# A change to a kernel

A Trainium2 kernel in Tile. Each change is traced through the code before it is run; then its result is given, and at the end why.

## The inputs

From the reference program:

~~~python
D_MODEL = 1024
BATCH = 1
SEQ = 512
DEPTH = 1
HG_HEADS = 8
HG_DK = 128
HG_DV = D_MODEL // HG_HEADS
HG_CHUNK = 64
RET_HEADS = 8
RET_DV = D_MODEL // RET_HEADS
RET_DK = RET_DV // 2
RET_CHUNK = 128
ROPE_BASE = 10000.0
EPS = 1e-6
HG_Q = HG_HEADS * HG_DK
HG_V = HG_HEADS * HG_DV
RET_Q = RET_HEADS * RET_DK
RET_V = RET_HEADS * RET_DV
SPLITS = [HG_Q, HG_Q, HG_V, HG_V, RET_Q, RET_Q, RET_V, RET_V, D_MODEL, D_MODEL]
D_IN = sum(SPLITS)
DEPTH_2 = 2
N_A_LAYERS = DEPTH_2 // 2
N_B_LAYERS = DEPTH_2 - N_A_LAYERS
CONV_WIDTH = 31
HEAD_DIM = 64
N_HEADS = D_MODEL // HEAD_DIM
N_KV_HEADS = N_HEADS // 4
GROUP = N_HEADS // N_KV_HEADS
WINDOW = 128
BLOCK = 128
N_BUCKETS = 32
MAX_DISTANCE = 128
D_FF = -(-8 * D_MODEL // (3 * 256)) * 256
NEG_INF = -1e30
_drawn_inputs = setup_inputs
def setup_inputs(seed=0):
    out = dict(first_inputs(seed))
    for name, value in second_inputs(seed + 1).items():
        if name != "x":
            out[name + "_2"] = value
    return out
def setup_inputs(seed=0):
    import zlib
    import numpy as np
    out = dict(_drawn_inputs(seed))
    spreads = {}
    factors = {'norm_g': 3.268,
     'b_ada': 3.12,
     'hg_lb_logits': 7.003,
     'hg_norm_g': 8.0,
     'ret_norm_g': 8.0,
     'conv_b_pw1_2': 3.627,
     'conv_ln_b_2': 3.868,
     'norm_kv_2': 4.274,
     'sinks_2': 8.0}
    for name, (base, spread) in spreads.items():
        noise = np.random.default_rng([zlib.crc32(name.encode()), seed]).standard_normal(out[name].shape)
        drawn = base * np.exp(spread * noise) if base else spread * noise
        out[name] = __import__('jax').numpy.asarray(drawn.astype(out[name].dtype))
    for name, factor in factors.items():
        out[name] = (out[name] * factor).astype(out[name].dtype)
    return out
~~~

## The kernel

This version passes the check below. Parts that the changes do not touch are left out, as marked.

~~~python
from contextlib import ExitStack
import numpy as np
import concourse.bass as bass
import concourse.tile as tile
from concourse import mybir
from concourse._compat import with_exitstack
F32 = mybir.dt.float32
F32R = mybir.dt.float32r
U8 = mybir.dt.uint8
AF = mybir.ActivationFunctionType
ALU = mybir.AluOpType
AX = mybir.AxisListType
PSUM = bass.MemoryType.PSUM
DRAM = bass.MemoryType.DRAM
P = 128
S = 512
D = 1024
NT = S // P
KD = D // P
EPS = 1e-6
NEG = -1e30
DFF = 2816
KF = DFF // P
TAPS = 31
AHEAD = 300
ON_VECTOR = (1, 2, 4)
ON_POOL = (0, 3)
SHARED = {4: 24}
HG_RATE = 0.5
RET_RATE = 0.6
BKT = 384
def _constants():
# ... lines 33 to 45 left out
    c["cs"] = np.stack([np.tile(np.cos(ang).astype(f32), (4, 1)),
                        np.tile(np.sin(ang).astype(f32), (4, 1))], 1)
# ... lines 48 to 66 left out
def block_kernel(ctx: ExitStack, tc, a, out):
    nc = tc.nc
    sb = ctx.enter_context(tc.tile_pool(name="sb", bufs=1))
    psp = ctx.enter_context(tc.tile_pool(name="psp", bufs=1, space=PSUM))
    drp = ctx.enter_context(tc.tile_pool(name="drp", bufs=1, space=DRAM))
    V, A, G, T = nc.vector, nc.scalar, nc.gpsimd, nc.tensor
    mult, add, sub = ALU.mult, ALU.add, ALU.subtract
    ctx.enter_context(tc.manual_schedule(engines={mybir.EngineType.PE}))
    def const(name, shape, dt=F32):
        return sb.tile(shape, dt, name=name, tag=name)
    def big(name, dt=F32, shape=None):
        return sb.tile(shape or [P, 4096], dt, name=name, tag="big", bufs=7)
    def scr(name, shape=(P, 512), dt=F32):
        return sb.tile(list(shape), dt, name=name, tag="scr", bufs=7)
    def mid(name, shape=(P, 1024), dt=F32):
        return sb.tile(list(shape), dt, name=name, tag="mid", bufs=6)
    def small(name, n, dt=F32):
        return sb.tile([P, n], dt, name=name, tag="small", bufs=24)
    def mm_ps(name="mm"):
        return psp.tile([P, 512], F32, name=name, tag="mm", bufs=4)
    def aux_ps(name="aux"):
        return psp.tile([P, 512], F32, name=name, tag="aux", bufs=4)
    w_in, w_out = a["w_in"][0], a["w_out"][0]
    w_pw1, w_pw2 = a["conv_w_pw1_2"][0], a["conv_w_pw2_2"][0]
    w_kv, w_q, w_o = a["w_kv_2"], a["w_q_2"][0], a["w_o_2"][0]
    plan = []
    def plan_fm(w, c0):
        plan.append((w, 0, KD, [(c0, P)], None))
    def plan_pair(w, cols, perm):
        for k0 in range(0, KD, 4):
            plan.append((w, k0, 4, cols, perm))
    def plan_tm(w, nk, c0, n=512, k_off=0):
        ch = 1024 // n
        for k0 in range(0, nk, ch):
            plan.append((w, k_off + k0, min(ch, nk - k0), [(c0, n)], None))
    def perm_rot():
        def src(z):
            return lambda t: t.rearrange("p k (h z i) -> p k h z i", h=4, z=2)[:, :, :, z, :]
        def dst(z):
            return lambda t: t.rearrange("p k (z h i) -> p k z h i", h=4, z=2)[:, :, z, :, :]
        return [(src(z), dst(z)) for z in range(2)]
    def perm_q():
        def src(z):
            return lambda t: t.rearrange("p k (z i e) -> p k z i e", z=2, i=2)[:, :, z, :, :]
        def dst(z):
            return lambda t: t.rearrange("p k (i z e) -> p k i z e", z=2, i=2)[:, :, :, z, :]
        return [(src(z), dst(z)) for z in range(2)]
    FF = (8, 7, 7)
    plan_tm(w_in, KD, 2 * D)
    plan_tm(w_in, KD, 2 * D + 512)
    for g in range(4):
        for c0 in (D, D + P, 0, P):
# ... lines 119 to 122 left out
    for c0 in (5 * D, 3 * D, 7 * D, 6 * D, 8 * D):
        for cg in range(2):
            plan_tm(w_in, KD, c0 + cg * 512)
    for cg in range(2):
        plan_tm(w_out, KD, cg * 512)
    for i in range(KD):
        plan_fm(w_pw1, i * P)
        plan_fm(w_pw1, D + i * P)
    for _ in range(2):
        for cg in range(2):
            plan_tm(w_pw2, KD, cg * 512)
    def plan_ffn(l):
        base = 0
        for half in FF:
            for m in range(base, base + half):
                plan_fm(a["ffn_w_up_2"][l], m * P)
                plan_fm(a["ffn_w_up_2"][l], DFF + m * P)
            for cg in range(2):
                plan_tm(a["ffn_w_down_2"][l], half, cg * 512, k_off=base)
            base += half
    plan_ffn(0)
    plan_fm(w_kv, 0)
    plan_fm(w_kv, P)
    plan_tm(w_kv, KD, 256, 256)
    for tt in range(2):
        for ip in range(2):
            plan_pair(w_q, [(tt * 512 + ip * 128, 128), (tt * 512 + ip * 128 + 256, 128)], perm_q())
    for tt in range(2):
        for cg in range(2):
            plan_tm(w_o, 4, cg * 512, k_off=4 * tt)
    plan_ffn(1)
    def load_w(w, k0, nk, cols):
        n = sum(c for _, c in cols)
        w32 = sb.tile([P, nk, n], F32, name="w32", tag="w32", bufs=3)
        wv = w[k0 * P:(k0 + nk) * P, :].rearrange("(k p) n -> p k n", p=P)
        o = 0
        for c0, c in cols:
            nc.sync.dma_start(out=w32[:, :, o:o + c], in_=wv[:, :, c0:c0 + c])
            o += c
        return w32
    def split_w(w32, perm):
        nk, n = w32.shape[1], w32.shape[2]
        hi = sb.tile([P, nk, n], F32R, name="whi", tag="whi", bufs=3)
        lo = sb.tile([P, nk, n], F32R, name="wlo", tag="wlo", bufs=3)
        with tc.high_priority(offset=AHEAD):
            for src, dst in perm or [(lambda t: t, lambda t: t)]:
                A.activation(out=dst(hi), in_=src(w32), func=AF.Copy)
                V.tensor_tensor(out=dst(lo), in0=src(w32), in1=dst(hi).bitcast(F32), op=sub)
        return hi, lo
# ... lines 172 to 174 left out
    def load_next():
        raw.append(load_w(*plan[len(raw)][:-1]))
    def split_next():
        if len(raw) == len(loaded):
            load_next()
        loaded.append(split_w(raw[len(loaded)], plan[len(loaded)][-1]))
    def take(w, k0, c0):
        i = taken[0]
        taken[0] += 1
        while len(loaded) < min(len(plan), i + 1 + ahead[0]):
            split_next()
        p = plan[i]
        assert p[1] == k0 and p[3][0][0] == c0 and p[0].tensor.name == w.tensor.name and p[0].offset == w.offset, (i, p, k0, c0)
        return loaded[i]
    def mm3(ps, lh, ll, rh, rl, start, stop):
        T.matmul(ps, lhsT=lh, rhs=rh, start=start, stop=False)
        T.matmul(ps, lhsT=lh, rhs=rl, start=False, stop=False)
        T.matmul(ps, lhsT=ll, rhs=rh, start=False, stop=stop)
    def fm_seq(w, tiles, xT, first=0, hook=None):
        xh, xl = xT
        ws, pss = [], []
        for c0, _ in tiles[:first]:
            ws.append(take(w, 0, c0))
            pss.append(mm_ps("fm"))
        for half in range(2):
            for i in range(first):
                hs = slice(half * 256, half * 256 + 256)
                for k in range(KD):
                    mm3(pss[i][:, hs], ws[i][0][:, k, :], ws[i][1][:, k, :], xh[:, k, hs], xl[:, k, hs],
                        k == 0, k == KD - 1)
                if half:
                    tiles[i][1](pss[i])
                if hook:
                    hook(half, i)
                yield
        for c0, evac in tiles[first:]:
            wh, wl = take(w, 0, c0)
            ps = mm_ps("fm")
            for k in range(KD):
                mm3(ps, wh[:, k, :], wl[:, k, :], xh[:, k, :], xl[:, k, :], k == 0, k == KD - 1)
                if k % 2 and k < KD - 1:
                    yield
            evac(ps)
            yield
    def fm_pair(w, c0, xT, evac):
        xh, xl = xT
        ps = [mm_ps(f"pair{m}") for m in range(2)]
# ... lines 222 to 233 left out
    def tm_seq(w, nk, c0, xT, evac, n=512, k_off=0, tail=1, hook=None, toks=range(NT)):
        xh, xl = xT
        ch = 1024 // n
        chunks = [(k0, min(ch, nk - k0)) for k0 in range(0, nk, ch)]
        ps = {t: mm_ps(f"tm{t}") for t in toks}
        def one(t, k0, k, wt):
            ts = slice(t * P, (t + 1) * P)
            mm3(ps[t][:, :n], xh[:, k0 + k, ts], xl[:, k0 + k, ts], wt[0][:, k, :], wt[1][:, k, :],
                k0 + k == 0, k0 + k == nk - 1)
        for k0, kk in chunks[:-tail]:
            wt = take(w, k_off + k0, c0)
            for k in range(kk):
                for t in toks:
                    one(t, k0, k, wt)
                    if t == 1:
                        yield
                yield
        wts = [take(w, k_off + k0, c0) for k0, _ in chunks[-tail:]]
        for t in toks:
            for (k0, kk), wt in zip(chunks[-tail:], wts):
                for k in range(kk):
                    one(t, k0, k, wt)
            evac(t, ps[t][:, :n])
            if hook:
                hook(t)
            yield
    side = []
    due = [0.0]
    def step():
        while side:
            try:
                next(side[0])
                return
            except StopIteration:
                side.pop(0)
    def go(gen, rate=0.0):
        for _ in gen:
            due[0] += rate
            while due[0] >= 1.0:
                due[0] -= 1.0
                step()
    def drain():
        while side:
            step()
    def rstd_of(ss, n, scale, name):
        r = small(name, n)
        V.tensor_scalar(out=r, in0=ss, scalar1=scale, scalar2=EPS, op0=mult, op1=add)
        G.tensor_tensor(out=r, in0=r, in1=mhalf[:, :n], op=ALU.pow)
        return r
    def sum_sq(x_t, name, parts=1):
        ss = small(name, parts)
        n = D // parts
        for i in range(parts):
            junk = scr("junk") if parts > 1 else mid("junk")
            A.activation(out=junk, in_=x_t[:, i * n:(i + 1) * n], func=AF.Square, accum_out=ss[:, i:i + 1])
        return ss
    def new_T(name):
        return big(name + "h", F32R, [P, KD, S]), big(name + "l", F32R, [P, KD, S])
    def transpose_t(src, t, dst):
        h, l = dst
        for q in range(2):
            ps = aux_ps("tr")
            for k in range(4):
                T.transpose(ps[:, k * P:(k + 1) * P], src[:, (4 * q + k) * P:(4 * q + k + 1) * P], ident)
            p3 = ps.rearrange("p (k q) -> p k q", k=4)
            hv, lv = h[:, 4 * q:4 * q + 4, t * P:(t + 1) * P], l[:, 4 * q:4 * q + 4, t * P:(t + 1) * P]
            A.activation(out=hv, in_=p3, func=AF.Copy)
            V.tensor_tensor(out=lv, in0=p3, in1=hv.bitcast(F32), op=sub)
    def transpose_k(src, k, evac):
        ps = aux_ps("tr")
        for t in range(NT):
            T.transpose(ps[:, t * P:(t + 1) * P], src[:, t, k * P:(k + 1) * P], ident)
        evac(k, ps)
    def split_plain(dst):
        h, l = dst
        def evac(k, ps):
            A.activation(out=h[:, k, :], in_=ps, func=AF.Copy)
            V.tensor_tensor(out=l[:, k, :], in0=ps, in1=h[:, k, :].bitcast(F32), op=sub)
        return evac
    def bcast_row(name, ap, n=D):
        t = sb.tile([P, n], F32, name=name, tag="row", bufs=3)
        nc.sync.dma_start(out=t, in_=bass.AP(tensor=ap.tensor, offset=ap.offset, ap=[[0, P], [1, n]]))
        return t
# ... lines 317 to 320 left out
    def ada_load(cols):
        w = big("wad", shape=[P, 8, 512])
        n = 512 // len(cols)
        for k0 in range(0, 8, 4):
            for i, c0 in enumerate(cols):
                nc.sync.dma_start(out=w[:, k0:k0 + 4, i * n:(i + 1) * n], in_=wa[:, k0:k0 + 4, c0:c0 + n])
        return w
    NF = KD // 2
# ... lines 329 to 341 left out
    mhalf = const("mhalf", [P, 32])
# ... lines 343 to 354 left out
        def finish():
            pv = aux_ps("pv")
            T.transpose(pv[:, :n], vrow[:n], ident[:n, :n])
            V.tensor_copy(vcol, pv[:, :n])
        return finish
    def col(name, i=0):
        return vecs[name][:, i:i + 1]
# ... lines 362 to 365 left out
    A.activation(out=sgc, in_=cT, func=AF.Sigmoid)
    V.tensor_tensor(out=cT, in0=cT, in1=sgc, op=mult)
# ... lines 368 to 381 left out
    V.tensor_scalar(out=bcol[:, 1, :], in0=bcol[:, 1, :], scalar1=1.0, scalar2=None, op0=add)
    hT = new_T("hT")
    vh = big("vh", shape=[P, NT, D])
    def evac_v(dst, cg):
        def ev(t, ps):
            A.activation(out=dst[:, t, cg * 512:(cg + 1) * 512], in_=ps, func=AF.Copy)
        return ev
    def ada_pe(w):
        pt = aux_ps("adat")
        for g in range(4):
            T.matmul(pt[g * 32:(g + 1) * 32, :], lhsT=cpad[:, g, :], rhs=w[:, 4 + g, :], start=True, stop=True)
        return pt
    def ada_dve(w, on_act=False):
        sv = scr("ada")
        if on_act:
            A.activation(out=sv, in_=w[:, 0, :], func=AF.Copy, scale=cT[:, 0:1])
        else:
            V.tensor_scalar(out=sv, in0=w[:, 0, :], scalar1=cT[:, 0:1], scalar2=None, op0=mult)
        for k in range(1, 4):
            V.scalar_tensor_tensor(out=sv, in0=w[:, k, :], scalar=cT[:, k:k + 1], in1=sv, op0=mult, op1=add)
        return sv
    def ada_join(pt, sv):
        V.tensor_tensor(out=sv, in0=pt, in1=sv, op=add)
        return sv
    trs, cps = {}, {}
    def h_transposes(fp):
        for k in (2 * fp, 2 * fp + 1):
            transpose_k(xn, k, lambda k, ps: trs.update({k: ps}))
    def columns(fp, part):
        ps = cps[fp] = aux_ps("adap")
        for j in range(4):
            T.matmul(ps[:, j:j + 1], lhsT=part[:, j * P:(j + 1) * P], rhs=ones[:, 0:1], start=True, stop=True)
    def scale_shift(fp):
        o = 2 * fp
        sv = scol[:, :, o:o + 2]
        V.tensor_tensor(out=sv, in0=cps[fp][:, :4].rearrange("p (s k) -> p s k", s=2), in1=bcol[:, :, o:o + 2], op=add)
        V.tensor_tensor(out=sv[:, 1, :], in0=sv[:, 1, :], in1=vecs["norm_g"][:, o:o + 2], op=mult)
    def h_first(k):
        ps = trs[k]
        t = trs[k] = scr("hs")
        A.activation(out=hT[0][:, k, :], in_=ps, func=AF.Identity, scale=scol[:, 1, k:k + 1], bias=scol[:, 0, k:k + 1])
        V.tensor_scalar(out=t, in0=ps, scalar1=scol[:, 1, k:k + 1], scalar2=scol[:, 0, k:k + 1], op0=mult, op1=add)
    def h_rest(k):
        V.tensor_tensor(out=hT[1][:, k, :], in0=trs[k], in1=hT[0][:, k, :].bitcast(F32), op=sub)
# ... lines 426 to 443 left out
        for _ in range(4):
# ... lines 445 to 455 left out
    V.tensor_tensor(out=lbm, in0=l0, in1=l1, op=ALU.max)
    V.tensor_tensor(out=lbe[:, 0:8], in0=l0, in1=lbm, op=sub)
    V.tensor_tensor(out=lbe[:, 8:16], in0=l1, in1=lbm, op=sub)
    A.activation(out=lbe, in_=lbe, func=AF.Exp)
    V.tensor_tensor(out=lbm, in0=lbe[:, 0:8], in1=lbe[:, 8:16], op=add)
    V.reciprocal(lbm, lbm)
    V.tensor_tensor(out=lb, in0=lbe[:, 0:8], in1=lbm, op=mult)
    V.tensor_scalar(out=omlb, in0=lb, scalar1=-1.0, scalar2=1.0, op0=mult, op1=add)
# ... lines 464 to 473 left out
    oA = big("oA", shape=[P, NT, D])
# ... lines 475 to 484 left out
        V.tensor_tensor(out=qt, in0=qt, in1=ft, op=mult)
# ... lines 486 to 549 left out
    for g in range(4):
        hg = big("hg", shape=[P, 4, 1024])
        def ev_f(j, g=g, hg=hg):
            def ev(ps):
                h = 2 * g + j
                js = slice(j * 512, (j + 1) * 512)
                sg = scr("sgf")
                A.activation(out=sg, in_=ps, func=AF.Sigmoid)
                V.tensor_scalar(out=hg[:, 0, js], in0=sg, scalar1=omlb[:, h:h + 1], scalar2=lb[:, h:h + 1],
                                op0=mult, op1=add)
                V.tensor_scalar(out=hg[:, 1, js], in0=hg[:, 0, js], scalar1=-1.0, scalar2=1.0, op0=mult, op1=add)
            return ev
        def ev_q(j, hg=hg):
            def ev(ps):
                sg = scr("sgq")
                A.activation(out=sg, in_=ps, func=AF.Sigmoid)
                V.tensor_tensor(out=hg[:, 2, j * 512:(j + 1) * 512], in0=ps, in1=sg, op=mult)
            return ev
# ... lines 568 to 572 left out
    qkt = big("qkt", shape=[P, 2, 2, 2, S])
    def rotate(dst):
        got = {}
        def ev(m, ps):
            x1, x2 = scr(f"rx{m}1"), scr(f"rx{m}2")
            V.tensor_tensor(out=x1, in0=ps, in1=cs[:, 0, :], op=mult)
            V.tensor_tensor(out=x2, in0=ps, in1=cs[:, 1, :], op=mult)
            got[m] = (x1, x2)
            if m == 0:
                return
            r1, r2 = scr("r1"), scr("r2")
            V.tensor_tensor(out=r1, in0=got[0][0], in1=got[1][1], op=sub)
            V.tensor_tensor(out=r2, in0=got[0][1], in1=got[1][0], op=add)
            for hh in range(4):
                for z, r in ((0, r1), (1, r2)):
                    p0 = (hh % 2) * 64 + z * 32
                    nc.sync.dma_start(out=dst[p0:p0 + 32, hh // 2, :], in_=r[hh * 32:(hh + 1) * 32, :])
        return ev
    for ni, base in ((0, 4 * D), (1, 4 * D + 512)):
# ... lines 592 to 594 left out
    for cg in range(2):
# ... lines 596 to 600 left out
        def table(hp):
            decs[hp] = mid("dec", (P, 2, 512))
            nc.gpsimd.dma_start(out=decs[hp], in_=a["decay"][:, 2 * hp:2 * hp + 2, :])
        def scores(h):
            dec = decs[h // 2][:, h % 2, :]
            qh = qkt[(h % 2) * 64:(h % 2) * 64 + 64, 0, h // 4, (h % 4) // 2, :]
            kh = qkt[(h % 2) * 64:(h % 2) * 64 + 64, 1, h // 4, (h % 4) // 2, :]
            st = [scr(f"st{i}") for i in range(3)]
            sts[h] = [st[0][:, 0:512], st[1][:, 0:384], st[2][:, 0:256], st[2][:, 256:384]]
            for j in range(4):
                n = 512 - j * P
                pa = aux_ps("rs")
                T.matmul(pa[:, :n], lhsT=kh[:, j * P:(j + 1) * P], rhs=qh[:, j * P:], start=True, stop=True)
                V.tensor_tensor(out=sts[h][j], in0=pa[:, :n], in1=dec[:, :n], op=mult)
        def outputs(h):
            po = aux_ps("ro")
            for t in range(4):
                for s in range(t + 1):
                    T.matmul(po[:, t * P:(t + 1) * P], lhsT=sts[h][s][:, (t - s) * P:(t - s + 1) * P],
                             rhs=rv[:, s, h * P:(h + 1) * P], start=(s == 0), stop=(s == t))
            A.activation(out=oB[:, :, h * P:(h + 1) * P], in_=po.rearrange("p (t e) -> p t e", t=4), func=AF.Copy)
# ... lines 622 to 634 left out
        ss = small(name + "ss", 32)
# ... lines 636 to 647 left out
    def ev_gate(o, cg, silu):
        def ev(t, ps):
            sg = scr("gs")
            A.activation(out=sg, in_=ps, func=AF.Sigmoid)
            if silu:
                V.tensor_tensor(out=sg, in0=ps, in1=sg, op=mult)
            ov = o[:, t, cg * 512:(cg + 1) * 512]
            V.tensor_tensor(out=ov, in0=ov, in1=sg, op=mult)
        return ev
    gb = bcast_row("gb", a["b_ada"][0, 2 * D:])
# ... lines 658 to 673 left out
    def small_weights():
# ... lines 675 to 680 left out
        for _ in range(16):
# ... lines 682 to 690 left out
        wds = drp.tile([4, KD, P, 8], F32, name="wds", tag="wds")
# ... lines 692 to 698 left out
        yield
    def both(*gens):
        gens = list(gens)
        while gens:
            for g in list(gens):
                if next(g, g) is g:
                    gens.remove(g)
            yield
    side.append(both(retention(), gate_mod(), small_weights()))
    for cg in range(2):
        go(tm_seq(w_in, KD, 3 * D + cg * 512, hT, ev_gate(oA, cg, True)), RET_RATE)
    for cg in range(2):
# ... lines 711 to 713 left out
    for cg in range(2):
# ... lines 715 to 718 left out
    mT = new_T("mT")
    def ev_m(cg):
        g = ev_gate(oB, cg, False)
        def ev(t, ps):
            g(t, ps)
            cs_ = slice(cg * 512, (cg + 1) * 512)
            V.tensor_tensor(out=oA[:, t, cs_], in0=oA[:, t, cs_], in1=oB[:, t, cs_], op=add)
        return ev
    def m_transposes(ks):
        for k in ks:
            transpose_k(oA, k, split_plain(mT))
            yield
    go(tm_seq(w_in, KD, 8 * D, hT, ev_m(0)))
    m0 = tm_seq(w_in, KD, 8 * D + 512, hT, ev_m(1))
    next(m0), next(m0)
    side.append(m_transposes(range(4)))
    go(m0, 0.3)
    drain()
    def residual(cg, scale=None):
        def ev(t, ps):
            xv = x[:, t, cg * 512:(cg + 1) * 512]
            if scale is None:
                V.tensor_tensor(out=xv, in0=ps, in1=xv, op=add)
            else:
                y = scr("y")
                V.tensor_tensor(out=y, in0=ps, in1=scale[:, cg * 512:(cg + 1) * 512], op=mult)
                V.tensor_tensor(out=xv, in0=xv, in1=y, op=add)
        return ev
    def norm_row(x_t, g_row, name, dst=None):
        ss = sum_sq(x_t, name + "s", 2)
        s1 = small(name + "t", 1)
        V.tensor_tensor(out=s1, in0=ss[:, 0:1], in1=ss[:, 1:2], op=add)
        r = rstd_of(s1, 1, 1.0 / D, name + "r")
        d = mid(name) if dst is None else dst
        V.scalar_tensor_tensor(out=d, in0=x_t, scalar=r[:, 0:1], in1=g_row, op0=mult, op1=mult)
        return d
    def last_projection(gens, dst, g_row, pre=None):
        xs = {}
        go(gens(0, residual(0), None))
        def ev(t, ps):
            residual(1)(t, ps)
        def hook(t):
            if pre:
                pre(t)
            xs[t] = norm_row(x[:, t, :], g_row, "nx")
            if t >= 2:
                transpose_t(xs[t - 2], t - 2, dst)
        go(gens(1, ev, hook))
        def rest(half, i):
            if half == 0 and i < 2:
                transpose_t(xs[2 + i], 2 + i, dst)
        return rest
    fgr = bcast_row("fgr", a["final_g"])
    cvT = new_T("cvT")
    side.append(m_transposes(range(4, 8)))
    wo0 = tm_seq(w_out, KD, 0, mT, residual(0, gb))
    for _ in range(5):
        next(wo0)
    drain()
    go(wo0)
    nmr = bcast_row("nmr", a["norm_mix_2"][0])
    xs = {}
    def wo_hook(t):
        xv = norm_row(x[:, t, :], fgr, "fg", dst=x[:, t, :])
        xs[t] = norm_row(xv, nmr, "nx")
        if t >= 3:
            transpose_t(xs[t - 3], t - 3, cvT)
    go(tm_seq(w_out, KD, 512, mT, residual(1, gb), tail=2, hook=wo_hook))
    transpose_t(xs[1], 1, cvT)
    def rest_cv(half, i):
        if half == 0 and i < 2:
            transpose_t(xs[2 + i], 2 + i, cvT)
    yc = big("yc", shape=[P, KD, S])
    apad = big("apad", shape=[P, 7, S + 32])
    for i in range(7):
# ... lines 794 to 796 left out
    def tap_w(i, j):
        return wdT[:, i, j % 4, j // 4:j // 4 + 1]
    def on_vector(i, ap_, n=TAPS):
        acc = aux_ps("acc")
        def tap(j):
            if j == 0:
                V.tensor_scalar(out=acc, in0=ap_[:, 0:S], scalar1=tap_w(i, 0), scalar2=col("b_dw", i), op0=mult, op1=add)
            else:
                V.scalar_tensor_tensor(out=yc[:, i, :] if j == TAPS - 1 else acc, in0=ap_[:, j:j + S],
                                       scalar=tap_w(i, j), in1=acc, op0=mult, op1=add)
        for j in range(n):
            taps.append(lambda j=j: tap(j))
        return lambda: V.tensor_tensor(out=yc[:, i, :], in0=yc[:, i, :], in1=acc, op=add)
    ptaps = []
    joins = []
    def on_pool(i, ap_, j0=0):
        def tap(j):
            if j == j0:
                A.activation(out=yc[:, i, :], in_=ap_[:, j:j + S], func=AF.Identity, scale=tap_w(i, j),
                             bias=0.0 if j0 else col("b_dw", i))
            else:
                pr = scr("pr")
                A.activation(out=pr, in_=ap_[:, j:j + S], func=AF.Copy, scale=tap_w(i, j))
                G.tensor_tensor(out=yc[:, i, :], in0=yc[:, i, :], in1=pr, op=add)
        for j in range(j0, TAPS):
            ptaps.append(lambda j=j: tap(j))
    def on_tensor(i, ap_):
        ad = drp.tile([P, S + 32], F32, name="ad", tag="ad", bufs=2)
# ... lines 825 to 830 left out
        G.tensor_tensor(out=wg, in0=m32.rearrange("p (o f) -> p o f", o=1).to_broadcast([P, 32, 32]),
                        in1=wcol[:, i, :].rearrange("p (n o) -> p n o", o=1).to_broadcast([P, 32, 32]), op=mult)
        def products(u0=0, n=S, between=None):
            py = aux_ps("py")
            for b in range(8):
                if between and b in (5, 6):
                    next(between)
                for g in range(4):
                    T.matmul(py[g * 32:(g + 1) * 32, :n], lhsT=wg[:, g * 8 + b, :],
                             rhs=rt[:, g, 4 * b + u0:4 * b + u0 + n], start=(b == 0), stop=(b == 7))
            A.activation(out=yc[:, i, u0:u0 + n], in_=py[:, :n], func=AF.Identity, bias=col("b_dw", i))
        return products
    tiles = []
    late = []
    for i in range(KD):
        box = {}
        def ev_a(ps, box=box):
            box["a"] = ps
        def ev_g(ps, i=i, box=box):
# ... lines 850 to 860 left out
            elif i in ON_POOL:
                on_pool(i, ap_)
            else:
                late.append(on_tensor(i, ap_))
        tiles += [(i * P, ev_a), (D + i * P, ev_g)]
    bp2 = bcast_row("bp2", a["conv_b_pw2_2"][0])
    for t in range(NT):
        for cg in range(2):
            xv = x[:, t, cg * 512:(cg + 1) * 512]
            G.tensor_tensor(out=xv, in0=xv, in1=bp2[:, cg * 512:(cg + 1) * 512], op=add)
    def conv_main():
        n = 0
        for _ in fm_seq(w_pw1, tiles, cvT, first=2, hook=rest_cv):
            n += 1
            for _ in range(2 if n % 4 else 1):
                if taps:
                    taps.pop(0)()
            for _ in range(1):
                if ptaps:
                    ptaps.pop(0)()
            yield
    go(conv_main())
    while taps or ptaps:
        if ptaps:
            ptaps.pop(0)()
# ... lines 886 to 889 left out
    HALF = S // 2
    stat_ps = []
    sqs = {}
    def centred(i, hs=slice(0, S)):
        if i not in sqs:
            sqs[i] = scr("lsq")
        V.tensor_tensor(out=yc[:, i, hs], in0=yc[:, i, hs], in1=shift[:, hs], op=sub)
        A.activation(out=sqs[i][:, hs], in_=yc[:, i, hs], func=AF.Square)
    def sums(tiles_, half, first):
        if first:
            stat_ps.append([mm_ps(f"st{half}{q}") for q in range(2)])
        hs = slice(half * HALF, (half + 1) * HALF)
        for q in range(2):
            for g, i in enumerate(tiles_):
                T.matmul(stat_ps[half][q][g * 32:(g + 1) * 32, :HALF], lhsT=ones[:, :32],
                         rhs=(sqs[i] if q else yc[:, i, :])[:, hs], start=first, stop=not first)
    sT = new_T("sT")
# ... lines 907 to 909 left out
        A.activation(out=sc_[:, :HALF], in_=stat_ps[half][0][:, :HALF], func=AF.Copy)
# ... lines 911 to 925 left out
        V.tensor_tensor(out=vr[:, 0:2], in0=vr[:, 0:2], in1=vr[:, 0:2], op=mult)
        V.scalar_tensor_tensor(out=vr[:, 0:2], in0=vr[:, 2:4], scalar=EPS, in1=vr[:, 0:2], op0=add, op1=sub)
        G.tensor_tensor(out=vr[:, 0:2], in0=vr[:, 0:2], in1=mhalf[:, :2], op=ALU.pow)
# ... lines 929 to 955 left out
    V.tensor_scalar(out=shift, in0=pm, scalar1=1.0 / 256, scalar2=None, op0=mult)
    g0, g1 = (0, 1, 2, 5), (3, 4, 6, 7)
# ... lines 958 to 961 left out
    for half in range(2):
# ... lines 963 to 965 left out
    lns = [layer_norm(half) for half in range(2)]
# ... lines 967 to 974 left out
    def ffn(l, fT, first_hook, last):
        wu, wdn = a["ffn_w_up_2"][l], a["ffn_w_down_2"][l]
        base = 0
        for hf, half in enumerate(FF):
            hh = big("hidh", F32R, [P, 8, S])
            hl = big("hidl", F32R, [P, 8, S])
            tl = []
            for i in range(half):
                box = {}
                def ev_g(ps, box=box):
                    sg = scr("fs")
                    A.activation(out=sg, in_=ps, func=AF.Sigmoid)
                    V.tensor_tensor(out=sg, in0=ps, in1=sg, op=mult)
                    box["s"] = sg
                def ev_u(ps, i=i, box=box, hh=hh, hl=hl):
                    hd = scr("hd")
                    V.tensor_tensor(out=hd, in0=ps, in1=box["s"], op=mult)
                    A.activation(out=hh[:, i, :], in_=hd, func=AF.Copy)
                    V.tensor_tensor(out=hl[:, i, :], in0=hd, in1=hh[:, i, :].bitcast(F32), op=sub)
                tl += [((base + i) * P, ev_g), (DFF + (base + i) * P, ev_u)]
            go(fm_seq(wu, tl, fT, first=3 if hf == 0 else 0, hook=first_hook if hf == 0 else None))
            def gens(cg, ev, hook, base=base, half=half, hh=hh, hl=hl, hf=hf):
                return tm_seq(wdn, half, cg * 512, (hh, hl), ev, k_off=base, hook=hook,
                              tail=2 if hf == 2 and cg else 1)
            if hf < 2:
                for cg in range(2):
                    go(gens(cg, residual(cg), None))
            else:
                last(gens)
            base += half
    fT0 = new_T("fT0")
    nf0 = bcast_row("nf0", a["norm_ffn_2"][0])
    xs0 = {}
    def pw2_hook(t):
        xs0[t] = norm_row(x[:, t, :], nf0, "nx")
        if t == 3:
            transpose_t(xs0[2], 2, fT0)
    for half in range(2):
        for cg in range(2):
            for n, _ in enumerate(tm_seq(w_pw2, KD, cg * 512, sT, residual(cg), hook=pw2_hook if cg else None,
                                         tail=2 if half and cg else 1, toks=range(2 * half, 2 * half + 2))):
                if not half and not cg:
                    if n == 2:
                        sums(g1, 1, False)
                        next(lns[1])
                    elif n in (4, 8, 9, 10):
                        next(lns[1], None)
                if half and cg and n in (0, 3):
                    transpose_t(xs0[n // 3], n // 3, fT0)
    def rest0(half, i):
        if half == 0 and i == 0:
            transpose_t(xs0[3], 3, fT0)
    brow = drp.tile([16, P, BKT], F32, name="brow", tag="brow")
    snk = const("snk", [P, 16])
    sap = a["sinks_2"]
    def bias_rows():
        oh = scr("oh", (32, BKT))
        nc.gpsimd.dma_start(out=oh, in_=a["onehot"])
        ng = scr("ng", (16, BKT))
        nc.gpsimd.dma_start(out=ng, in_=a["negrow"])
        rb = const("rb", [32, 16])
        nc.gpsimd.dma_start(out=rb, in_=a["rel_bias_2"])
        nc.gpsimd.dma_start(out=snk, in_=bass.AP(tensor=sap.tensor, offset=sap.offset, ap=[[0, P], [1, 16]]))
        pb = aux_ps("pb")
        T.matmul(pb[:16, :BKT], lhsT=rb, rhs=oh, start=True, stop=True)
        V.tensor_tensor(out=ng, in0=pb[:16, :BKT], in1=ng, op=add)
        nc.gpsimd.dma_start(out=brow, in_=ng.rearrange("h (o v) -> h o v", o=1).to_broadcast([16, P, BKT]))
    an = [None] * NT
    def last_ffn0(gens):
        bias_rows()
        go(gens(0, residual(0), None))
        def hook(t):
            ss = sum_sq(x[:, t, :], "ans", 2)
            s1 = small("ant", 1)
            V.tensor_tensor(out=s1, in0=ss[:, 0:1], in1=ss[:, 1:2], op=add)
            rs[t] = rstd_of(s1, 1, 1.0 / D, "anr")
            an[t] = mid("an")
            V.scalar_tensor_tensor(out=an[t], in0=x[:, t, :], scalar=rs[t][:, 0:1], in1=gkv, op0=mult, op1=mult)
            if t >= 2:
                transpose_t(an[t - 2], t - 2, kvT)
        go(gens(1, residual(1), hook))
    rs = {}
    kvT = new_T("kvT")
    gkv = bcast_row("gkv", a["norm_kv_2"])
    ffn(0, fT0, rest0, last_ffn0)
    aT = new_T("aT")
    gaq = bcast_row("gaq", a["norm_mix_2"][1])
    def rest_kv(half, i):
        if half == 0 and i < 2:
            transpose_t(an[2 + i], 2 + i, kvT)
    def q_norm(t):
        d = mid("aq")
        V.scalar_tensor_tensor(out=d, in0=x[:, t, :], scalar=rs[t][:, 0:1], in1=gaq, op0=mult, op1=mult)
        return d
    def q_transposes():
        d = q_norm(0)
        for t in range(NT):
            yield
            dn = q_norm(t + 1) if t + 1 < NT else None
            yield
            transpose_t(d, t, aT)
            d = dn
    kT = mid("kT", (P, 2, S))
    vv = mid("vv", (P, NT, 256))
    def ev_k(m):
        return lambda ps: A.activation(out=kT[:, m, :], in_=ps, func=AF.Copy)
    def ev_vv(t, ps):
        A.activation(out=vv[:, t, :], in_=ps, func=AF.Copy)
    go(fm_seq(w_kv, [(0, ev_k(0)), (P, ev_k(1))], kvT, first=2, hook=rest_kv))
    side.append(q_transposes())
    go(tm_seq(w_kv, KD, 256, kvT, ev_vv, n=256), 0.7)
# ... lines 1086 to 1089 left out
    qTb = big("qTb", shape=[P, 4, 2, S])
    def q_proj(tt):
        for ip in range(2):
            def ev(m, ps, ip=ip):
                A.activation(out=qTb[:, tt * 2 + ip, m, :], in_=ps, func=AF.Copy)
            yield from fm_pair(w_q, tt * 512 + ip * 128, aT, ev)
# ... lines 1096 to 1099 left out
        tt, z = kv // 2, kv % 2
        rows = slice(z * 64, z * 64 + 64)
        k0 = 0 if n else P
        nk = 256 - k0
# ... lines 1104 to 1115 left out
        V.tensor_reduce(out=m4, in_=sc[:, :, k0:], axis=AX.X, op=ALU.max)
        V.tensor_tensor(out=m4, in0=m4, in1=sk, op=ALU.max)
        V.tensor_tensor(out=es, in0=sk, in1=m4, op=sub)
        V.tensor_scalar(out=m4, in0=m4, scalar1=-1.0, scalar2=None, op0=mult)
        A.activation(out=es, in_=es, func=AF.Exp)
# ... lines 1121 to 1123 left out
        V.tensor_tensor(out=sm, in0=sm, in1=es, op=add)
# ... lines 1125 to 1157 left out
        A.activation(out=oh, in_=p3, func=AF.Copy)
        V.tensor_tensor(out=ol, in0=p3, in1=oh.bitcast(F32), op=sub)
    def attention():
        att_a(0)
        yield
        att_a(1)
        yield
        for i in range(len(groups)):
            att_b(i)
            if i + 2 < len(groups):
                att_a(i + 2)
            yield
            att_c(i)
            yield
    oT = new_T("oT")
    go(q_proj(0))
    side.append(attention())
    step(), step()
    go(q_proj(1), 12 / 16)
    def wo_part(tt, cg, ev, hook=None, tail=1):
        return tm_seq(w_o, 4, cg * 512, (oT[0][:, 4 * tt:], oT[1][:, 4 * tt:]), ev, k_off=4 * tt, hook=hook, tail=tail)
    for _ in range(7):
        step()
    for cg in range(2):
        go(wo_part(0, cg, residual(cg)), 0.75)
    drain()
    fT1 = new_T("fT1")
    rest1 = last_projection(lambda cg, ev, hook: wo_part(1, cg, ev, hook, tail=2 if cg else 1), fT1,
                            bcast_row("nf1", a["norm_ffn_2"][1]))
    nfr = bcast_row("nfr", a["norm_final_2"])
    def last_ffn1(gens):
        go(gens(0, residual(0), None))
        def hook(t):
            o = norm_row(x[:, t, :], nfr, "ot")
            nc.sync.dma_start(out=out[0, t * P:(t + 1) * P, :], in_=o)
        go(gens(1, residual(1), hook))
    ffn(1, fT1, rest1, last_ffn1)
    assert taken[0] == len(plan)
_INS = ["x", "c", "norm_g", "w_ada", "b_ada", "w_in", "hg_lb_logits", "hg_norm_g", "ret_norm_g", "w_out", "final_g",
        "norm_mix_2", "norm_ffn_2", "conv_w_pw1_2", "conv_b_pw1_2", "conv_w_dw_2", "conv_b_dw_2", "conv_ln_g_2",
        "conv_ln_b_2", "conv_w_pw2_2", "conv_b_pw2_2", "norm_kv_2", "w_kv_2", "w_q_2", "w_o_2", "sinks_2",
        "rel_bias_2", "ffn_w_up_2", "ffn_w_down_2", "norm_final_2"]
def kernel(**inputs):
    import concourse.bacc as _bacc
    from concourse.bass_utils import run_bass_kernel_spmd as _run
    nc = _bacc.Bacc("TRN2", target_bir_lowering=False, num_devices=1)
    arrays, args = {}, {}
    data = {n: inputs[n] for n in _INS}
    data.update(_constants())
    for name, v in data.items():
        v = np.ascontiguousarray(v)
        arrays[f"in_{name}_dram"] = v
        args[name] = nc.dram_tensor(f"in_{name}_dram", v.shape, mybir.dt.from_np(v.dtype), kind="ExternalInput").ap()
    out = nc.dram_tensor("out_0_dram", (1, S, D), F32, kind="ExternalOutput").ap()
# ... lines 1212 to 1216 left out
~~~

## The check

Each version is built for the chip and then run in the instruction-level simulator with its race detector on. The run must end, and the outputs must be finite and agree with the reference within bounds. A version can fail by a data race, a semaphore race, a deadlock, NaN or inf, wrong values, a read of memory that it has not written, or a refusal by the build. The simulator fills memory that was never written with NaN and refuses most reads of bytes that still belong to an earlier tile. Tile gives a tile its slot at its first write; tiles of one tag take their slots in the order in which the code first writes them, while other ready work may be reordered; a deadlock over slots is found when the kernel is built. The race detector takes semaphore waits and drains, with what follows from them, as order. Queue order serves between TensorE's matmuls and transposes, except in the row-tile case below; on another engine it does not order a compute instruction's write after an earlier compute instruction's read, whatever the distance. It also counts as data races, when nothing orders them, two engines on one PSUM bank and 32-partition quadrant, reads included; two matmuls from different row tiles of one tiling mode into one bank and quadrant; and two Pool instructions in which different Q7 cores both read or both write the same 16 partitions, the cores being counted from each operand's start partition. A wait on an engine's compute instruction covers its earlier compute instructions. Most reads of SBUF or PSUM bytes last written under another tensor's name are refused, padding included.

## Change 1, to the kernel above

~~~diff
--- before.py
+++ after.py
@@ -99,6 +99,10 @@
         ch = 1024 // n
         for k0 in range(0, nk, ch):
             plan.append((w, k_off + k0, min(ch, nk - k0), [(c0, n)], None))
+    def plan_halves(w, nk, k_off=0):
+        for _ in range(2):
+            for cg in range(2):
+                plan_tm(w, nk, cg * 512, k_off=k_off)
     def perm_rot():
         def src(z):
             return lambda t: t.rearrange("p k (h z i) -> p k h z i", h=4, z=2)[:, :, :, z, :]
@@ -123,22 +127,22 @@
     for c0 in (5 * D, 3 * D, 7 * D, 6 * D, 8 * D):
         for cg in range(2):
             plan_tm(w_in, KD, c0 + cg * 512)
-    for cg in range(2):
-        plan_tm(w_out, KD, cg * 512)
+    plan_halves(w_out, KD)
     for i in range(KD):
         plan_fm(w_pw1, i * P)
         plan_fm(w_pw1, D + i * P)
-    for _ in range(2):
-        for cg in range(2):
-            plan_tm(w_pw2, KD, cg * 512)
+    plan_halves(w_pw2, KD)
     def plan_ffn(l):
         base = 0
         for half in FF:
             for m in range(base, base + half):
                 plan_fm(a["ffn_w_up_2"][l], m * P)
                 plan_fm(a["ffn_w_up_2"][l], DFF + m * P)
-            for cg in range(2):
-                plan_tm(a["ffn_w_down_2"][l], half, cg * 512, k_off=base)
+            if l == 0 and base + half == KF:
+                plan_halves(a["ffn_w_down_2"][l], half, base)
+            else:
+                for cg in range(2):
+                    plan_tm(a["ffn_w_down_2"][l], half, cg * 512, k_off=base)
             base += half
     plan_ffn(0)
     plan_fm(w_kv, 0)
@@ -147,9 +151,9 @@
     for tt in range(2):
         for ip in range(2):
             plan_pair(w_q, [(tt * 512 + ip * 128, 128), (tt * 512 + ip * 128 + 256, 128)], perm_q())
-    for tt in range(2):
-        for cg in range(2):
-            plan_tm(w_o, 4, cg * 512, k_off=4 * tt)
+    for cg in range(2):
+        plan_tm(w_o, 4, cg * 512)
+    plan_halves(w_o, 4, 4)
     plan_ffn(1)
     def load_w(w, k0, nk, cols):
         n = sum(c for _, c in cols)
@@ -245,7 +249,7 @@
             for k in range(kk):
                 for t in toks:
                     one(t, k0, k, wt)
-                    if t == 1:
+                    if t == 1 and len(toks) == NT:
                         yield
                 yield
         wts = [take(w, k_off + k0, c0) for k0, _ in chunks[-tail:]]
@@ -289,9 +293,9 @@
         return ss
     def new_T(name):
         return big(name + "h", F32R, [P, KD, S]), big(name + "l", F32R, [P, KD, S])
-    def transpose_t(src, t, dst):
+    def transpose_t(src, t, dst, qs=(0, 1)):
         h, l = dst
-        for q in range(2):
+        for q in qs:
             ps = aux_ps("tr")
             for k in range(4):
                 T.transpose(ps[:, k * P:(k + 1) * P], src[:, (4 * q + k) * P:(4 * q + k + 1) * P], ident)
@@ -732,9 +736,13 @@
     m0 = tm_seq(w_in, KD, 8 * D + 512, hT, ev_m(1))
     next(m0), next(m0)
     side.append(m_transposes(range(4)))
-    go(m0, 0.3)
+    for n, _ in enumerate(m0):
+        if n >= 2 and side:
+            step()
+        if n >= 12:
+            transpose_t(oA[:, n - 12, :], n - 12, mT, (1,))
     drain()
-    def residual(cg, scale=None):
+    def residual(cg, scale=None, ss=None):
         def ev(t, ps):
             xv = x[:, t, cg * 512:(cg + 1) * 512]
             if scale is None:
@@ -743,51 +751,59 @@
                 y = scr("y")
                 V.tensor_tensor(out=y, in0=ps, in1=scale[:, cg * 512:(cg + 1) * 512], op=mult)
                 V.tensor_tensor(out=xv, in0=xv, in1=y, op=add)
+            if ss is not None:
+                if t not in ss:
+                    ss[t] = small("ss", 2)
+                A.activation(out=scr("junk"), in_=xv, func=AF.Square, accum_out=ss[t][:, cg:cg + 1])
         return ev
-    def norm_row(x_t, g_row, name, dst=None):
-        ss = sum_sq(x_t, name + "s", 2)
+    def rstd_x(ss, t, name):
         s1 = small(name + "t", 1)
-        V.tensor_tensor(out=s1, in0=ss[:, 0:1], in1=ss[:, 1:2], op=add)
-        r = rstd_of(s1, 1, 1.0 / D, name + "r")
-        d = mid(name) if dst is None else dst
-        V.scalar_tensor_tensor(out=d, in0=x_t, scalar=r[:, 0:1], in1=g_row, op0=mult, op1=mult)
+        V.tensor_tensor(out=s1, in0=ss[t][:, 0:1], in1=ss[t][:, 1:2], op=add)
+        return rstd_of(s1, 1, 1.0 / D, name + "r")
+    def norm_row(ss, t, g_row, name):
+        r = rstd_x(ss, t, name)
+        d = mid(name)
+        V.scalar_tensor_tensor(out=d, in0=x[:, t, :], scalar=r[:, 0:1], in1=g_row, op0=mult, op1=mult)
         return d
-    def last_projection(gens, dst, g_row, pre=None):
-        xs = {}
-        go(gens(0, residual(0), None))
-        def ev(t, ps):
-            residual(1)(t, ps)
+    def in_halves(gens, dst, norm, scale=None, between=None):
+        ss, xs = {}, {}
         def hook(t):
-            if pre:
-                pre(t)
-            xs[t] = norm_row(x[:, t, :], g_row, "nx")
-            if t >= 2:
-                transpose_t(xs[t - 2], t - 2, dst)
-        go(gens(1, ev, hook))
-        def rest(half, i):
-            if half == 0 and i < 2:
-                transpose_t(xs[2 + i], 2 + i, dst)
+            xs[t] = norm(ss, t)
+        for half in range(2):
+            for cg in range(2):
+                last = half and cg
+                for n, _ in enumerate(gens(cg, residual(cg, scale, ss), hook=hook if cg else None, tail=2 if last else 1,
+                                           toks=range(2 * half, 2 * half + 2))):
+                    if between:
+                        between(half, cg, n)
+                    if last and n < 2:
+                        transpose_t(xs[n], n, dst)
+        def rest(half, i, of=3):
+            if half == 0 and i in (0, of - 1):
+                transpose_t(xs[2 if i == 0 else 3], 2 if i == 0 else 3, dst)
         return rest
     fgr = bcast_row("fgr", a["final_g"])
     cvT = new_T("cvT")
-    side.append(m_transposes(range(4, 8)))
-    wo0 = tm_seq(w_out, KD, 0, mT, residual(0, gb))
-    for _ in range(5):
-        next(wo0)
-    drain()
-    go(wo0)
     nmr = bcast_row("nmr", a["norm_mix_2"][0])
-    xs = {}
-    def wo_hook(t):
-        xv = norm_row(x[:, t, :], fgr, "fg", dst=x[:, t, :])
-        xs[t] = norm_row(xv, nmr, "nx")
-        if t >= 3:
-            transpose_t(xs[t - 3], t - 3, cvT)
-    go(tm_seq(w_out, KD, 512, mT, residual(1, gb), tail=2, hook=wo_hook))
-    transpose_t(xs[1], 1, cvT)
-    def rest_cv(half, i):
-        if half == 0 and i < 2:
-            transpose_t(xs[2 + i], 2 + i, cvT)
+    def two_norms(ss, t):
+        y = mid("xg")
+        V.tensor_tensor(out=y, in0=x[:, t, :], in1=fgr, op=mult)
+        st = small("st", 2)
+        A.activation(out=mid("junk"), in_=y, func=AF.Square, accum_out=st[:, 1:2])
+        V.tensor_tensor(out=st[:, 0:1], in0=ss[t][:, 0:1], in1=ss[t][:, 1:2], op=add)
+        V.tensor_scalar(out=st[:, 0:1], in0=st[:, 0:1], scalar1=1.0 / D, scalar2=EPS, op0=mult, op1=add)
+        e = small("ste", 1)
+        V.tensor_scalar(out=e, in0=st[:, 0:1], scalar1=EPS, scalar2=None, op0=mult)
+        V.scalar_tensor_tensor(out=st[:, 1:2], in0=st[:, 1:2], scalar=1.0 / D, in1=e, op0=mult, op1=add)
+        G.tensor_tensor(out=st, in0=st, in1=mhalf[:, :2], op=ALU.pow)
+        d = mid("nx")
+        V.scalar_tensor_tensor(out=d, in0=y, scalar=st[:, 1:2], in1=nmr, op0=mult, op1=mult)
+        A.activation(out=x[:, t, :], in_=y, func=AF.Copy, scale=st[:, 0:1])
+        return d
+    def last_m(half, cg, n):
+        if half == 0 and cg == 0 and n < 2:
+            transpose_t(oA[:, 2 + n, :], 2 + n, mT, (1,))
+    rest_cv = in_halves(lambda cg, ev, **kw: tm_seq(w_out, KD, cg * 512, mT, ev, **kw), cvT, two_norms, gb, last_m)
     yc = big("yc", shape=[P, KD, S])
     apad = big("apad", shape=[P, 7, S + 32])
     for i in range(7):
@@ -870,7 +886,7 @@
             G.tensor_tensor(out=xv, in0=xv, in1=bp2[:, cg * 512:(cg + 1) * 512], op=add)
     def conv_main():
         n = 0
-        for _ in fm_seq(w_pw1, tiles, cvT, first=2, hook=rest_cv):
+        for _ in fm_seq(w_pw1, tiles, cvT, first=3, hook=rest_cv):
             n += 1
             for _ in range(2 if n % 4 else 1):
                 if taps:
@@ -993,37 +1009,25 @@
                     V.tensor_tensor(out=hl[:, i, :], in0=hd, in1=hh[:, i, :].bitcast(F32), op=sub)
                 tl += [((base + i) * P, ev_g), (DFF + (base + i) * P, ev_u)]
             go(fm_seq(wu, tl, fT, first=3 if hf == 0 else 0, hook=first_hook if hf == 0 else None))
-            def gens(cg, ev, hook, base=base, half=half, hh=hh, hl=hl, hf=hf):
-                return tm_seq(wdn, half, cg * 512, (hh, hl), ev, k_off=base, hook=hook,
-                              tail=2 if hf == 2 and cg else 1)
+            def gens(cg, ev, base=base, half=half, hh=hh, hl=hl, **kw):
+                return tm_seq(wdn, half, cg * 512, (hh, hl), ev, k_off=base, **kw)
             if hf < 2:
                 for cg in range(2):
-                    go(gens(cg, residual(cg), None))
+                    go(gens(cg, residual(cg)))
             else:
                 last(gens)
             base += half
     fT0 = new_T("fT0")
     nf0 = bcast_row("nf0", a["norm_ffn_2"][0])
-    xs0 = {}
-    def pw2_hook(t):
-        xs0[t] = norm_row(x[:, t, :], nf0, "nx")
-        if t == 3:
-            transpose_t(xs0[2], 2, fT0)
-    for half in range(2):
-        for cg in range(2):
-            for n, _ in enumerate(tm_seq(w_pw2, KD, cg * 512, sT, residual(cg), hook=pw2_hook if cg else None,
-                                         tail=2 if half and cg else 1, toks=range(2 * half, 2 * half + 2))):
-                if not half and not cg:
-                    if n == 2:
-                        sums(g1, 1, False)
-                        next(lns[1])
-                    elif n in (4, 8, 9, 10):
-                        next(lns[1], None)
-                if half and cg and n in (0, 3):
-                    transpose_t(xs0[n // 3], n // 3, fT0)
-    def rest0(half, i):
-        if half == 0 and i == 0:
-            transpose_t(xs0[3], 3, fT0)
+    def ln_steps(half, cg, n):
+        if half or cg:
+            return
+        if n == 1:
+            sums(g1, 1, False)
+        for _ in range((0, 1, 1, 0, 3)[n] if n < 5 else 0):
+            next(lns[1], None)
+    rest0 = in_halves(lambda cg, ev, **kw: tm_seq(w_pw2, KD, cg * 512, sT, ev, **kw), fT0,
+                      lambda ss, t: norm_row(ss, t, nf0, "nx"), between=ln_steps)
     brow = drp.tile([16, P, BKT], F32, name="brow", tag="brow")
     snk = const("snk", [P, 16])
     sap = a["sinks_2"]
@@ -1039,29 +1043,23 @@
         T.matmul(pb[:16, :BKT], lhsT=rb, rhs=oh, start=True, stop=True)
         V.tensor_tensor(out=ng, in0=pb[:16, :BKT], in1=ng, op=add)
         nc.gpsimd.dma_start(out=brow, in_=ng.rearrange("h (o v) -> h o v", o=1).to_broadcast([16, P, BKT]))
-    an = [None] * NT
+    rs = {}
+    def norm_kv(ss, t):
+        rs[t] = rstd_x(ss, t, "an")
+        d = mid("an")
+        V.scalar_tensor_tensor(out=d, in0=x[:, t, :], scalar=rs[t][:, 0:1], in1=gkv, op0=mult, op1=mult)
+        return d
     def last_ffn0(gens):
         bias_rows()
-        go(gens(0, residual(0), None))
-        def hook(t):
-            ss = sum_sq(x[:, t, :], "ans", 2)
-            s1 = small("ant", 1)
-            V.tensor_tensor(out=s1, in0=ss[:, 0:1], in1=ss[:, 1:2], op=add)
-            rs[t] = rstd_of(s1, 1, 1.0 / D, "anr")
-            an[t] = mid("an")
-            V.scalar_tensor_tensor(out=an[t], in0=x[:, t, :], scalar=rs[t][:, 0:1], in1=gkv, op0=mult, op1=mult)
-            if t >= 2:
-                transpose_t(an[t - 2], t - 2, kvT)
-        go(gens(1, residual(1), hook))
-    rs = {}
+        rests.append(in_halves(gens, kvT, norm_kv))
+    rests = []
     kvT = new_T("kvT")
     gkv = bcast_row("gkv", a["norm_kv_2"])
     ffn(0, fT0, rest0, last_ffn0)
     aT = new_T("aT")
     gaq = bcast_row("gaq", a["norm_mix_2"][1])
     def rest_kv(half, i):
-        if half == 0 and i < 2:
-            transpose_t(an[2 + i], 2 + i, kvT)
+        rests[0](half, i, 2)
     def q_norm(t):
         d = mid("aq")
         V.scalar_tensor_tensor(out=d, in0=x[:, t, :], scalar=rs[t][:, 0:1], in1=gaq, op0=mult, op1=mult)
@@ -1174,23 +1172,28 @@
     side.append(attention())
     step(), step()
     go(q_proj(1), 12 / 16)
-    def wo_part(tt, cg, ev, hook=None, tail=1):
-        return tm_seq(w_o, 4, cg * 512, (oT[0][:, 4 * tt:], oT[1][:, 4 * tt:]), ev, k_off=4 * tt, hook=hook, tail=tail)
+    def wo_part(tt, cg, ev, **kw):
+        return tm_seq(w_o, 4, cg * 512, (oT[0][:, 4 * tt:], oT[1][:, 4 * tt:]), ev, k_off=4 * tt, **kw)
     for _ in range(7):
         step()
     for cg in range(2):
         go(wo_part(0, cg, residual(cg)), 0.75)
     drain()
     fT1 = new_T("fT1")
-    rest1 = last_projection(lambda cg, ev, hook: wo_part(1, cg, ev, hook, tail=2 if cg else 1), fT1,
-                            bcast_row("nf1", a["norm_ffn_2"][1]))
+    nf1 = bcast_row("nf1", a["norm_ffn_2"][1])
+    rest1 = in_halves(lambda cg, ev, **kw: wo_part(1, cg, ev, **kw), fT1, lambda ss, t: norm_row(ss, t, nf1, "nx"))
     nfr = bcast_row("nfr", a["norm_final_2"])
     def last_ffn1(gens):
-        go(gens(0, residual(0), None))
+        ss = {}
+        go(gens(0, residual(0, None, ss)))
         def hook(t):
-            o = norm_row(x[:, t, :], nfr, "ot")
-            nc.sync.dma_start(out=out[0, t * P:(t + 1) * P, :], in_=o)
-        go(gens(1, residual(1), hook))
+            r = rstd_x(ss, t, "ot")
+            o = mid("ot")
+            for cg in range(2):
+                cs_ = slice(cg * 512, (cg + 1) * 512)
+                V.scalar_tensor_tensor(out=o[:, cs_], in0=x[:, t, cs_], scalar=r[:, 0:1], in1=nfr[:, cs_], op0=mult, op1=mult)
+                (nc.scalar if cg else nc.sync).dma_start(out=out[0, t * P:(t + 1) * P, cs_], in_=o[:, cs_])
+        go(gens(1, residual(1, None, ss), hook=hook, tail=2))
     ffn(1, fT1, rest1, last_ffn1)
     assert taken[0] == len(plan)
 _INS = ["x", "c", "norm_g", "w_ada", "b_ada", "w_in", "hg_lb_logits", "hg_norm_g", "ret_norm_g", "w_out", "final_g",
~~~

### Trace

1. Diff in order.
   - `plan_halves` and the plan for `w_out`, `w_pw2`, the third down projection of `ffn(0)` and `w_o` part 1: order of weight chunks, tags w32/whi/wlo.
   - `tm_seq`: the extra yield only with four tokens.
   - `transpose_t`: argument `qs`, aux banks.
   - The `m0` loop: transposes of `oA` into `mT`.
   - `residual(..., ss)`: squares into `small` and `scr`.
   - `rstd_x`, `norm_row`, `in_halves`, `two_norms`, `last_m`: tags small, mid, scr, row; `x`; `cvT`.
   - Conv `first=3`; `ffn` `gens`; `ln_steps`; `norm_kv`/`rests`; `wo_part`; `last_ffn1` with split output DMAs.

2. Does `take`'s assertion hold? `in_halves` runs half 0 cg 0, cg 1, then half 1 cg 0, cg 1. `plan_halves` has exactly that order. For `w_out`, each call takes k0 = 0,2,4,6, with c0 0 or 512. The last FFN part has base 15, half 7, and 15+7 = 22 = `KF`, so `l == 0` plans k0 = 15,17,19,21 (the last with one k) four times. `tm_seq` forms chunks (0,2),(2,2),(4,2),(6,1) plus k_off 15: equal. `ffn(1)` keeps two passes, and `last_ffn1` runs two. For `w_o`, two passes with k_off 0 match `wo_part(0)`, then four with k_off 4, chunks 4 and 6, match `wo_part(1)`. The final `taken[0] == len(plan)` holds as well.

3. Do the `m0` transposes read finished gates? This pass has 4 chunks, tail 1: 3*2*2 = 12 yields, then four at t = 0..3. Two are consumed first, so n = 0..9 are matmul yields and n = 10..13 follow evac of t = 0..3. At n = 12 token 0 is read, at 13 token 1; both are gated. `qs=(1,)` gives columns 512..1023, k = 4..7. Side work does k = 0..3 for all tokens at n = 2..5 and is popped at n = 6. Columns 0..511 were finished by `ev_m(0)`.

4. Is `mT` complete before use? Half 0 reads tokens 0 and 1 only: k 0..3 from `m_transposes(range(4))`, k 4..7 from step 3. `last_m` at half 0, cg 0, n = 0,1 writes tokens 2 and 3, q = 1. Half 1 reads them two passes later. All eight k of four tokens have a writer before the read, so no NaN arises here. TensorE is manually scheduled, and its transposes stand in this emitted order.

5. Do the hooks in `in_halves` cover all tokens? With two tokens, a KD pass with tail 1 yields 6+2, and with tail 2 yields 4+2. In the last pass n = 0,1 are matmul yields, and `xs[0]`, `xs[1]` came from half 0, cg 1. For `w_o` part 1 with tail 2, `chunks[:-2]` is empty, so n = 0,1 are token yields; again two yields exist. `rest` with `of=3` transposes token 2 at i = 0 and token 3 at i = 2. Conv, FFN 0 and FFN 1 use `first=3`, so i = 2 occurs. KV uses `first=2` and passes 2: i = 0 and 1. The half-1 matmuls over columns 256..511 come after both.

6. Is `two_norms` the same function? Let y = x·g. Old: x1 = y·r1, with r1 = (Σx²/D+EPS)^-1/2, then x1·r2·nmr. The product r1·r2 is (Σy²/D + EPS/r1²)^-1/2 = (Σy²/D + EPS·(Σx²/D+EPS))^-1/2. The code puts Σx²/D+EPS in `st[:,0]`, `e = EPS*st0`, and `st1 = st1/D + e`, then takes pow with `mhalf`. `d = y*st1*nmr` and `x = y*st0` agree. Both columns of `st` are written before G reads them. EPS alone appears in no wrong place.

7. Does the per-half square sum see final `x`? `residual` issues the Square after the V add into `xv`, column cg of `ss[t]`. Cg 0 and cg 1 cover both columns; the hook runs after cg 1's evac. In `two_norms` the ScalarE write of `x[:, t, :]` follows VectorE's read of x for y; these are tile accesses, so a semaphore orders them. The later bp2 add on Pool reads after that write. `accum_out` into one [P,1] column is the form `sum_sq` had. The Trainium skill's PSUM page bans GpSimd from PSUM; the Pool operands here are SBUF.

8. Slots. `mid` has 6: first writes go y0,j0,d0,y1,j1,d1,y2,j2,d2,y3,j3,d3. When y3 is written, d2 can be live, plus y2/j2, which end with their own A/V instructions. Even if d2 needed d0's slot, the release is the transpose of `xs[0]`, which needs only d0 and aux banks, not d2. No cycle. `row` has 3: `gb`, `fgr`, `nmr` are live together, as before; `bp2` waits for `gb`'s last evac, which does not need it. `small` has 24: at most four `ss`, four `rs` and short ones. `scr`: y and junk die at once.

9. Conv with `first=3`: three weights are held, and any fourth split waits for weight 0's half-1 matmuls. Those need the token 2 and 3 transposes, whose evacuations do not need weights; the FFN already holds three. PSUM mm: 3 banks, then i = 1's `ev_g` frees pair 0, `ev_a` of tile 1 keeps one, tile 3 takes another. Four are never exceeded. Taps: yields go from 4+56 = 60 to 6+52 = 58; the trailing `while taps or ptaps` empties the rest. The three `acc` banks start after the hook transposes, fewer than 4 aux. The value of `ahead` and lines 850-860 are left out.

10. `ln_steps`: the old code gave lns[1] 1+4 = 5 nexts; the new table gives 1+1+0+3 = 5 by n = 4 of an 8-yield pass. `sums(g1,1,False)` at n = 1 comes before the first next. The new `scr("junk")` begins only at n = 6, after the `sqs` tiles were read. Stat half 1 releases its two mm banks before cg 1 of half 0 asks for two, and half 1's tokens of `sT` are needed later still. `layer_norm`'s body is left out; its number of steps and order are kept.

11. Names: `norm_kv` reads `gkv` and `rs`, both set before the `ffn(0)` call; `rests` too. `rest_kv` runs later. `gens(cg, residual(cg))` fits the new signature, and hook, tail, toks pass through `**kw`. For the output, two V writes fill halves of `o`, each followed by its DMA from the sync or scalar queue, disjoint columns of `out`. Both are plain fp32 HWDGE copies, which the Trainium skill's DMA page allows from SP and ACT.

12. Weighing: no read lacks a writer and no slot cycle was found. The riskiest access is half 0 of `w_out` reading `mT` tokens 0 and 1 for k 4..7, closed by `transpose_t(oA[:, n - 12, :], n - 12, mT, (1,))` at n = 12, 13. Next is token 3 of `cvT`, closed by `i in (0, of - 1)` with `first=3`. The remaining doubt is slot pressure in unseen lines. The forecast is that it passes.

Verdict before the run: it passes the check (chance of passing: 86 in 100).

### Result

The version passed the check.

## Why change 1 passed

A near version read memory that it had not written, or went out of bounds:

~~~text
RuntimeError: Attempt to read data for sbuf tensor mTh_3561 (id: 420) accessed memory that's potentially conflicting with
  - rv_2006 (line 78, id: 237)
~~~

From that version to this one:

~~~diff
--- before.py
+++ after.py
@@ -740,6 +740,6 @@
         if n >= 2 and side:
             step()
-        if n >= 14:
-            transpose_t(oA[:, n - 14, :], n - 14, mT, (1,))
+        if n >= 12:
+            transpose_t(oA[:, n - 12, :], n - 12, mT, (1,))
     drain()
     def residual(cg, scale=None, ss=None):
@@ -1025,5 +1025,5 @@
         if n == 1:
             sums(g1, 1, False)
-        for _ in range((0, 1, 1, 0, 2)[n] if n < 5 else 0):
+        for _ in range((0, 1, 1, 0, 3)[n] if n < 5 else 0):
             next(lns[1], None)
     rest0 = in_halves(lambda cg, ev, **kw: tm_seq(w_pw2, KD, cg * 512, sT, ev, **kw), fT0,
~~~

The easiest place to break is the filling of `mT` for tokens 0 and 1, k = 4..7. `m_transposes(range(4))` covers only k = 0..3 and `last_m` covers only tokens 2 and 3. The remaining part has one writer, the transpose inside the `m0` loop.

A pass of `tm_seq` over `KD` with four tokens yields 3·2·2 + 4 = 16 times. Two are spent by `next(m0), next(m0)`, so `enumerate(m0)` gives n = 0..13. Token t's gate has been emitted by n = 10 + t. The passing bound `n >= 12` fires at 12 and 13, for tokens 0 and 1, whose gates are complete.

With the near version's `n >= 14` the body never runs. Columns 0..255 of k = 4..7 in both halves of `mT` then have no writer before `w_out`'s first pass reads them. The simulator refused a read of `mTh` whose bytes were last written as `rv`, an earlier tile. The message does not name the reader; it is likely a matmul of `w_out`'s half 0 at k = 4. The other line that differs gives `lns[1]` four steps instead of five; it writes no part of `mT`, so it is not the fault reported, and this run does not show what it would do alone. The rule comes from the stated check and the message: most reads of bytes under another tensor's name are refused. On a chip the near version would likely take stale data silently; not run.

The trace in hindsight. The forecast was right. Steps 3 and 4 decided it: recounted, 12 + 4 yields less two give n = 0..13, and every token and k of `mT` has a writer before its read. Step 12 named this very access as the riskiest. Step 10 rested partly on `layer_norm`, left out, for the release of the stat banks, and step 9 left `ahead` and the tap setup unseen. The pass settles, for the build and simulator, the doubts over slots and over the five steps of `lns[1]`; it says nothing about the chip.

To carry over. When a write is tied to a generator's trip number, subtract the trips consumed beforehand and check that the condition fires for every piece the next reader needs, and only after that piece's inputs are emitted.
